# A change to a kernel

A Trainium2 kernel in Tile for eight cores. Each change is traced through the code before it is run; then its result is given, and at the end why.

## The inputs

From the reference program:

~~~python
D_MODEL = 1024
BATCH = 1
SEQ = 2048
DEPTH = 1
MIX_WIDTH = D_MODEL
ATT_WIDTH = MIX_WIDTH // 2
CONV_WIDTH = MIX_WIDTH - ATT_WIDTH
ATT_HEADS = 4
ATT_DH = ATT_WIDTH // (2 * ATT_HEADS)
ATT_VH = 2 * ATT_DH
CONV_GROUPS = 8
CONV_K = 3
D_FF = ((8 * D_MODEL // 3 + 255) // 256) * 256
N_BUCKETS = 32
MAX_DISTANCE = 128
Q_BLOCK = 128
EPS = 1e-6
IN_WIDTH = 3 * ATT_WIDTH + 3 * CONV_WIDTH
kernel_name = 'hybrid_diffattn_shortconv_encoder'
_drawn_inputs = setup_float32
def setup_float32(seed: int = 0) -> dict:
    key = jax.random.key(0)
    ks = jax.random.split(key, 20)
    f32 = jnp.float32
    nrm = lambda k, shape, scale: jax.random.normal(k, shape, f32) * scale
    return {
        'x': jax.random.normal(ks[0], (BATCH, SEQ, D_MODEL), f32),
        'norm_mix_g': 1.0 + nrm(ks[1], (DEPTH, D_MODEL), 0.02),
        'w_in': nrm(ks[2], (DEPTH, D_MODEL, IN_WIDTH), D_MODEL ** -0.5),
        'lambda_q1': nrm(ks[3], (DEPTH, ATT_DH), 0.1),
        'lambda_k1': nrm(ks[4], (DEPTH, ATT_DH), 0.1),
        'lambda_q2': nrm(ks[5], (DEPTH, ATT_DH), 0.1),
        'lambda_k2': nrm(ks[6], (DEPTH, ATT_DH), 0.1),
        'subln_g': 1.0 + nrm(ks[7], (DEPTH, ATT_VH), 0.02),
        'rel_bias': nrm(ks[8], (N_BUCKETS, ATT_HEADS), 0.5),
        'conv_w': nrm(ks[9], (DEPTH, CONV_K, CONV_WIDTH), CONV_K ** -0.5),
        'w_out': nrm(ks[10], (DEPTH, MIX_WIDTH, D_MODEL), MIX_WIDTH ** -0.5),
        'norm_ffn_g': 1.0 + nrm(ks[11], (DEPTH, D_MODEL), 0.02),
        'w_gate': nrm(ks[12], (DEPTH, D_MODEL, D_FF), D_MODEL ** -0.5),
        'w_up': nrm(ks[13], (DEPTH, D_MODEL, D_FF), D_MODEL ** -0.5),
        'w_down': nrm(ks[14], (DEPTH, D_FF, D_MODEL), D_FF ** -0.5),
        'final_g': 1.0 + nrm(ks[15], (D_MODEL,), 0.02),
    }
def setup_float32(seed=0):
    import zlib
    import numpy as np
    out = dict(_drawn_inputs(seed))
    spreads = {}
    factors = {'lambda_q1': 4.691,
     'lambda_k1': 3.414,
     'lambda_q2': 8.0,
     'subln_g': 5.848,
     'norm_ffn_g': 4.87,
     'final_g': 2.859}
    for name, (base, spread) in spreads.items():
        noise = np.random.default_rng([zlib.crc32(name.encode()), seed]).standard_normal(out[name].shape)
        drawn = base * np.exp(spread * noise) if base else spread * noise
        out[name] = __import__('jax').numpy.asarray(drawn.astype(out[name].dtype))
    for name, factor in factors.items():
        out[name] = (out[name] * factor).astype(out[name].dtype)
    return out
def setup_inputs():
    return {k: jnp.asarray(v).astype(jnp.bfloat16) for k, v in setup_float32(0).items()}
~~~

## The kernel

This version passes the check below. Parts that the changes do not touch are left out, as marked.

~~~python
import math
from contextlib import ExitStack
import numpy as np
import ml_dtypes
import concourse.bass as bass
import concourse.tile as tile
from concourse import mybir
from concourse.bass_isa import ReduceOp
from concourse.libnrt import PhysicalAddress, get_dma_mask_from_physical, logical_to_physical_core_id
F32 = mybir.dt.float32
BF = mybir.dt.bfloat16
ACT = mybir.ActivationFunctionType
OP = mybir.AluOpType
AX = mybir.AxisListType
ET = mybir.EngineType
D, S, R = 1024, 2048, 256
H, NF, DFF = 4, 22, 2816
EPS = 1e-6
VP = 130
VO, QO, NO, CW = R, R + 2 * VP, 2 * R + 2 * VP, 2 * R + 2 * VP + 4
SAFE = 56.0
EVERY = [list(range(8))]
def input_shard_spec():
    return {}
def _bucket(rel):
    n_half, max_exact = 16, 8
    ret = np.where(rel > 0, n_half, 0).astype(np.int32)
    n = np.abs(rel).astype(np.int32)
    nf = np.maximum(n, 1).astype(np.float32)
    large = max_exact + (
        np.log(nf / np.float32(max_exact)) / np.float32(math.log(128 / max_exact)) * np.float32(n_half - max_exact)
    ).astype(np.int32)
    large = np.minimum(large, n_half - 1)
    return ret + np.where(n < max_exact, n, large)
# ... lines 35 to 49 left out
def kernel(tc, ins, outs):
    nc = tc.nc
    out = outs[0][:]
    ins = {k: v[:] for k, v in ins.items()}
# ... lines 54 to 56 left out
    ident_d = nc.inline_tensor(np.eye(128, dtype=np.float32).astype(ml_dtypes.bfloat16), name="ident")
    scratch = nc.dram_tensor("bias_rows", [128, 512], BF)
# ... lines 59 to 63 left out
    base = (pid // 4) * 4
    with ExitStack() as st:
        cp = st.enter_context(tc.sbuf_pool(name="const", bufs=1))
        wp = st.enter_context(tc.sbuf_pool(name="wts", bufs=10))
        ps = st.enter_context(tc.psum_pool(name="ps", bufs=3))
# ... lines 69 to 72 left out
        x_sb = cp.tile([128, 2, D], BF, name="x_sb")
        xh = wk.tile([2, D], BF, name="xh", tag="oz")
        core = cp.tile([128, 32], F32, name="core")
        ident = cp.tile([128, 128], BF, name="ident")
        vec = ap.tile([32, 128], BF, name="vec")
        relb = cp.tile([32, 1], BF, name="relb")
        far = cp.tile([128, 2], BF, name="far")
        onehot = ap.tile([32, 512], BF, name="onehot")
        relrow = cp.tile([1, 32], BF, name="relrow")
        lam_v = ap.tile([128, 4, 64], BF, name="lam_v")
        fg = cp.tile([128, D], BF, name="fg")
        for rt in range(2):
# ... lines 85 to 87 left out
        def load_w(src):
            t = wp.tile([128, 8, 512], BF, name="w", tag="w")
            nc.sync.dma_start(out=t[:, :, : src.shape[-1]], in_=src)
            return t
# ... lines 92 to 102 left out
        def big():
            return ps.tile([128, 2, 512], F32, name="s", tag="s")
        def bank(i):
            return ps.tile([128, 512], F32, name=f"acc{i}", tag=f"acc{i}", bufs=1)
        warm = wk.tile([128, 512], BF, name="warm", tag="sg")
        nc.vector.memset(warm[:], 0.0)
        def busy(n):
            wps = bank(1)
            for _ in range(n):
                nc.tensor.matmul(wps[:], warm[:, 0:128], warm[:], start=True, stop=True)
# ... lines 113 to 120 left out
        mhalf = cp.tile([128, 2], F32, name="mhalf")
        nc.gpsimd.memset(mhalf[:], -0.5)
        ones = cp.tile([128, 1], BF, name="ones")
        nc.gpsimd.memset(ones[:], 1.0)
        euler = cp.tile([128, 1], F32, name="euler")
        nc.gpsimd.memset(euler[:], math.e)
        def rstd_of(dst, a, b, p=128):
            m = wk.tile([128, 1], F32, name="m", tag="m", bufs=4)
            nc.vector.scalar_tensor_tensor(out=m[:p, :], in0=a, scalar=EPS, in1=b, op0=OP.add, op1=OP.add)
            return nc.gpsimd.tensor_tensor(out=dst, in0=m[:p, :], in1=mhalf[:p, 0:1], op=OP.pow)
        def sq_act(src, acc_out, n=D):
            s_ = wk.tile([128, 512], BF, name="sqa", tag="sqa")
            nc.scalar.activation(s_[: src.shape[0], : src.shape[1]], src, ACT.Square, scale=n**-0.5, accum_out=acc_out)
        def sq_dve(src, acc_out, n=D):
            s_ = wk.tile([128, 512], BF, name="sqd", tag="sqd")
            nc.vector.scalar_tensor_tensor(
                out=s_[: src.shape[0], : src.shape[1]], in0=src, scalar=1.0 / n, in1=src, op0=OP.mult, op1=OP.mult,
                accum_out=acc_out,
            )
        ss = cp.tile([128, 3, 2], F32, name="ss")
        rstd = cp.tile([128, 4], F32, name="rstd")
        u = wk.tile([128, 2, D], BF, name="u", tag="P")
        uh = wk.tile([2, D], BF, name="uh", tag="oz")
        uT = ap.tile([128, 8, R + 2], BF, name="uT")
        gm = cp.tile([128, 32], F32, name="gm")
        def norm_sums(rt):
            sq_act(x_sb[:, rt, 0:512], ss[:, rt, 0:1])
            sq_dve(x_sb[:, rt, 512:1024], ss[:, rt, 1:2])
            rstd_of(rstd[:, rt : rt + 1], ss[:, rt, 0:1], ss[:, rt, 1:2])
        def norm_T(rt):
            nc.vector.tensor_scalar_mul(u[:, rt, :], x_sb[:, rt, :], rstd[:, rt : rt + 1])
            tp = ps.tile([128, 8, 128], BF, name="tp", tag="s")
            for t in range(8):
                nc.tensor.transpose(tp[:, t, :], u[:, rt, t * 128 : (t + 1) * 128], ident[:])
            return tp
        def norm_g(rt, tp):
            for a in (0, 4):
                nc.vector.tensor_tensor(
                    out=uT[:, a : a + 4, 1 + rt * 128 : 1 + (rt + 1) * 128],
                    in0=tp[:, a : a + 4, :],
                    in1=gm[:, a : a + 4].unsqueeze(2).to_broadcast([128, 4, 128]),
                    op=OP.mult,
                )
        vps = ps.tile([128, 32], BF, name="vps", tag="s")
# ... lines 165 to 179 left out
        def after_norms(ins_):
            tc.add_manual_dep(
                ins_.ins, halo_pow.ins.name,
                mybir.DependencyInfo(mybir.DependencyClass.NoSync, mybir.DependencyReason.DATA), reason="norms first",
            )
        kv = wk.tile([128, 8, CW], BF, name="kv", tag="P")
        kva = ap.tile([128, 8, CW], BF, name="kva")
# ... lines 187 to 190 left out
        for rt in range(2):
# ... lines 192 to 199 left out
        for hp in range(2):
            if hp == 1:
                rows = ap.tile([128, 512], BF, name="rows")
# ... lines 203 to 206 left out
                W = ap.tile([128, 384], BF, name="W")
# ... lines 208 to 210 left out
                hps = ps.tile([128, 64], BF, name="hps", tag="acc0", bufs=1)
                tph = hps[:, 0:16].rearrange("p (t i) -> p t i", t=8)
                vps = hps[:, 32:64]
                for t in range(8):
                    nc.tensor.transpose(tph[:, t, :], uh[:, t * 128 : (t + 1) * 128], ident[0:2, 0:2])
                nc.tensor.transpose(vps[:, 0:29], vec[0:29, :], ident[0:29, 0:29])
                for i, col in ((0, 0), (1, R + 1)):
                    nc.vector.tensor_tensor(
                        out=uT[:, :, col : col + 1], in0=tph[:, :, i : i + 1], in1=gm[:, 0:8].unsqueeze(2), op=OP.mult
                    )
                nc.vector.tensor_copy(out=gm[:, 8:29], in_=vps[:, 8:29])
            p_ = big()
            for i in range(2):
                h = hp * 2 + i
                for t in range(8):
                    nc.tensor.matmul(
                        p_[:, i, 0:R], w_q[:, t, h * 128 : (h + 1) * 128], uT[:, t, 1 : R + 1], start=t == 0, stop=t == 7
                    )
            for d, eng in ((0, nc.scalar.mul), (1, nc.vector.tensor_scalar_mul)):
                eng(ks[:, d, hp * 2 : hp * 2 + 2, QO : QO + R], p_[:, :, 0:R], 0.125)
        oa = [ap.tile([128, 8, 128], F32, name=f"oa{rt}") for rt in range(2)]
        sqs = oa[0][:].rearrange("p s r -> p (s r)").bitcast(BF).rearrange("p (j h r) -> p j h r", j=2, h=H)
        for j, o_ in ((0, 0), (1, QO)):
            nc.gpsimd.tensor_tensor(
                out=sqs[:, j], in0=ks[:, 0, :, o_ : o_ + R], in1=ks[:, 0, :, o_ : o_ + R], op=OP.mult
            )
        fb = cp.tile([128, 2], F32, name="fb")
        dfar = cp.tile([128, 1], F32, name="dfar")
        nb = cp.tile([128, 5], F32, name="nb")
        farb = cp.tile([128, 16], F32, name="farb")
        lc = cp.tile([128, 1], F32, name="lc")
        nc.vector.tensor_copy(out=fb[:], in_=far[:])
        nc.vector.tensor_sub(dfar[:], fb[:, 0:1], fb[:, 1:2])
        nc.vector.tensor_scalar(
            out=farb[:], in0=core[:, 0:16], scalar1=dfar[:], scalar2=fb[:, 1:2], op0=OP.mult, op1=OP.add
        )
        nc.vector.tensor_scalar_mul(nb[:, 4:5], fb[:, 1:2], -1.0)
        for i, col in ((0, 0), (2, 1)):
            nc.vector.tensor_scalar(
                out=nb[:, i : i + 2], in0=core[:, 16 + i : 18 + i], scalar1=fb[:, col : col + 1], scalar2=-1.0,
                op0=OP.mult, op1=OP.mult,
            )
        lp = cp.tile([128, 2, 64], F32, name="lp")
        ls = cp.tile([128, 2], F32, name="ls")
        nlam = cp.tile([128, 1], F32, name="nlam")
        nc.vector.tensor_mul(lp[:, 0, :], lam_v[:, 0, :], lam_v[:, 1, :])
        nc.vector.tensor_mul(lp[:, 1, :], lam_v[:, 2, :], lam_v[:, 3, :])
        nc.vector.tensor_reduce(out=ls[:], in_=lp[:], axis=AX.X, op=OP.add)
        lim = cp.tile([1, 2], F32, name="lim")
        nc.vector.tensor_reduce(out=lim[:, 0:1], in_=relrow[:], axis=AX.X, op=OP.max)
        nc.vector.tensor_reduce(out=lim[:, 1:2], in_=relrow[:], axis=AX.X, op=OP.min)
        nc.vector.scalar_tensor_tensor(
            out=lim[:, 0:1], in0=lim[:, 1:2], scalar=-1.0, in1=lim[:, 0:1], op0=OP.mult, op1=OP.max
        )
        nc.vector.tensor_scalar(out=lim[:, 0:1], in0=lim[:, 0:1], scalar1=-2.0, scalar2=SAFE, op0=OP.mult, op1=OP.add)
        nc.vector.tensor_scalar_max(lim[:, 0:1], lim[:, 0:1], 0.0)
        nc.vector.tensor_mul(lim[:, 1:2], lim[:, 0:1], lim[:, 0:1])
        nc.vector.tensor_scalar_mul(gm[:, 29:30], gm[:, 28:29], 0.8)
        for rt in range(2):
            p_ = big()
            for t in range(8):
                nc.tensor.matmul(
                    p_[:, 0, :], uT[:, t, 1 + rt * 128 : 129 + rt * 128], w_v[:, t, :], start=t == 0, stop=t == 7
                )
            for d, eng in ((0, nc.scalar.copy), (1, nc.vector.tensor_copy)):
                eng(
                    out=ks[:, d, :, VO + rt * VP : VO + rt * VP + 128],
                    in_=p_[:, 0, :].rearrange("p (h e) -> p h e", h=H),
                )
        norms = ps.tile([128, H, 2, 2], F32, name="norms", tag="acc0", bufs=1)
        for h in range(H):
            for j in range(2):
                for rt in range(2):
                    nc.tensor.matmul(
                        norms[:, h, j, rt : rt + 1], sqs[:, j, h, rt * 128 : (rt + 1) * 128], ones[:], start=True, stop=True
                    )
        nc.vector.tensor_copy(
            out=ks[:, :, :, NO : NO + 4].rearrange("p d h (j t) -> p d h j t", j=2),
            in_=norms[:].unsqueeze(1).to_broadcast([128, 2, H, 2, 2]),
        )
        with tc.collective(replica_groups=EVERY, shared_outs=[kva[:]], sems=1) as cc:
            inc = cc.remote_dma_broadcast_einops(
                kva[:], kv[:], remote_sem=cc.sems[0], rearrange="R p S f -> S p R f"
            )
            cc.wait_inc(cc.sems[0], inc, acquire=[kva[:]])
        trigger = cc.last_trigger.ins
        def gate(dma):
            tc.add_manual_dep(
                dma.ins, trigger.name,
                mybir.DependencyInfo(mybir.DependencyClass.Sync, mybir.DependencyReason.DATA), reason="behind the gather",
            )
        w_bg = wp.tile([128, 8, 512], BF, name="w", tag="w")
# ... lines 303 to 308 left out
        for i in range(6):
            sl = slice(i * 512, min(DFF, (i + 1) * 512))
            w_g.append(load_w(wgr[:, :, sl]))
            w_u.append(load_w(wur[:, :, sl]))
        wdr = w_down.rearrange("(t p) n -> p t n", p=128)
        w_d = []
        for i in range(6):
            t = wp.tile([128, 4, D], BF, name="w", tag="w")
            n = min(4, NF - 4 * i)
            nc.sync.dma_start(out=t[:, :n, :], in_=wdr[:, 4 * i : 4 * i + n, :])
            w_d.append(t)
        gate(nc.gpsimd.dma_start(out=fg[:], in_=ins["final_g"].unsqueeze(0).to_broadcast([128, D])))
        mixT = cp.tile([128, 8, R], BF, name="mixT")
        c4 = cp.tile([128, 4, R], F32, name="c4", tag="x1")
        for ct in range(4):
            if ct == 1:
                expW = ap.tile([128, 384], BF, name="expW")
                EP = ap.tile([128, 2, 128], BF, name="EP")
                EN = ap.tile([128, 2, 128], BF, name="EN")
                nc.scalar.activation(expW[:], W[:], ACT.Exp, bias=nb[:, 4:5])
                nc.scalar.activation(lc[:], dfar[:], ACT.Exp)
                for a in range(2):
                    nc.scalar.activation(EP[:, a, :], W[:, 256:384], ACT.Exp, bias=nb[:, a : a + 1], scale=core[:, 16 + a : 17 + a])
                    nc.scalar.activation(EN[:, a, :], W[:, 0:128], ACT.Exp, bias=nb[:, 2 + a : 3 + a], scale=core[:, 18 + a : 19 + a])
                nc.scalar.activation(ls[:], ls[:], ACT.Exp)
                E = ap.tile([128, 2, 2, 2, 2, 128], BF, name="E")
                after_norms(nc.gpsimd.memset(E[:], 1.0))
                for rt in range(2):
                    for sl in range(2):
                        for kt in range(2):
                            for m in range(2):
                                b = 2 * sl + kt - 2 * m - rt
                                dst = E[:, rt, sl, kt, m, :]
                                if abs(b) <= 1:
                                    nc.gpsimd.tensor_copy(out=dst, in_=expW[:, (1 - b) * 128 : (2 - b) * 128])
                                elif b < 0:
                                    nc.gpsimd.tensor_copy(out=dst, in_=lc[:].to_broadcast([128, 128]))
            p_ = big()
            for half, w_ in ((0, w_cg), (1, w_hv)):
                for t in range(8):
                    nc.tensor.matmul(
                        p_[:, half, 0 : R + 2], w_[:, t, ct * 128 : (ct + 1) * 128], uT[:, t, :], start=t == 0, stop=t == 7
                    )
            if ct == 2:
                n8 = cp.tile([128, 2], BF, name="n8")
                nc.vector.tensor_reduce(
                    out=n8[:], in_=kva[:, :, NO : NO + 4].rearrange("p r (j t) -> p j r t", j=2), axis=AX.XY, op=OP.max
                )
                nmx = ps.tile([1, 2, 128], F32, name="nmx", tag="acc0", bufs=1)
                for j in range(2):
                    nc.tensor.matmul(nmx[:, j, :], n8[:, j : j + 1], ident[:], start=True, stop=True)
                most = cp.tile([1, 3], F32, name="most")
                safe = cp.tile([1, 1], mybir.dt.int32, name="safe")
                nc.vector.tensor_reduce(out=most[:, 0:2], in_=nmx[:], axis=AX.X, op=OP.max)
                nc.vector.tensor_mul(most[:, 2:3], most[:, 0:1], most[:, 1:2])
                nc.vector.tensor_tensor(out=safe[:], in0=most[:, 2:3], in1=lim[:, 1:2], op=OP.is_le)
                qT = ap.tile([128, 2, 4, 128], BF, name="qT")
                nc.vector.tensor_copy(
                    out=qT[:].rearrange("p t m r -> p m t r"),
                    in_=kva[:, bass.ds(base, 4), QO : QO + R].rearrange("p m (t r) -> p m t r", t=2),
                )
            cg = wk.tile([128, R + 2], F32, name="cg", tag="cg")
            g_ = wk.tile([128, R + 2], F32, name="g_", tag="g_")
            nc.scalar.copy(out=cg[:], in_=p_[:, 0, 0 : R + 2])
            nc.vector.tensor_mul(g_[:], cg[:], p_[:, 1, 0 : R + 2])
            nc.scalar.mul(c4[:, ct, :], g_[:, 0:R], gm[:, 16 + ct : 17 + ct])
            for k in (1, 2):
                nc.vector.scalar_tensor_tensor(
                    out=c4[:, ct, :], in0=g_[:, k : k + R], scalar=gm[:, 16 + 4 * k + ct : 17 + 4 * k + ct],
                    in1=c4[:, ct, :], op0=OP.mult, op1=OP.add,
                )
        nc.vector.tensor_sub(nlam[:], ls[:, 1:2], ls[:, 0:1])
        nc.vector.tensor_scalar_add(nlam[:], nlam[:], -(0.8 - 0.6))
        ot = [ap.tile([128, 8, 128], F32, name=f"ot{rt}") for rt in range(2)]
        for rt in range(2):
            after_norms(nc.gpsimd.memset(ot[rt][:], 0.0))
        def guarded():
            S2 = [wk.tile([128, 4, 2, 512], F32, name="S2", tag="P") for _ in range(2)]
            ea = oa[0]
            pbuf = oa[1][:].rearrange("p s r -> p (s r)").bitcast(BF).rearrange("p (i c k) -> p i c k", i=2, c=2)
            mx = wk.tile([128, 2, 256], F32, name="mx", tag="oz")
            zs = wk.tile([128, 2, 256], F32, name="zs", tag="oz")
            ed = wk.tile([128, 128], F32, name="ed", tag="sqa")
            o2 = wk.tile([128, 256], F32, name="o2", tag="o")
            r2 = wk.tile([128, 256], F32, name="r2", tag="o")
            for rt in range(2):
                for sl in range(2):
                    for kt in range(2):
                        for m in range(2):
                            b = 2 * sl + kt - 2 * m - rt
                            dst = ea[:, sl * 4 + kt * 2 + m, :]
                            if abs(b) <= 1:
                                nc.gpsimd.tensor_scalar(
                                    out=dst, in0=W[:, (1 - b) * 128 : (2 - b) * 128], scalar1=fb[:, 1:2], scalar2=None,
                                    op0=OP.subtract,
                                )
                            elif b < 0:
                                nc.gpsimd.tensor_copy(out=dst, in_=dfar[:].to_broadcast([128, 128]))
                            else:
                                nc.gpsimd.memset(dst, 0.0)
                for a in range(2):
                    w0, col, i = (256, 16 + a, a) if rt == 0 else (0, 18 + a, 2 + a)
                    nc.gpsimd.tensor_scalar(
                        out=ed[:], in0=W[:, w0 : w0 + 128], scalar1=core[:, col : col + 1], scalar2=nb[:, i : i + 1],
                        op0=OP.mult, op1=OP.add,
                    )
                    for r in range(8):
                        s_ = big()
                        for kt in range(2):
                            for c in range(2):
                                nc.tensor.matmul(
                                    s_[:, c, kt * R : (kt + 1) * R],
                                    kva[c * 64 : (c + 1) * 64, r, kt * 128 : (kt + 1) * 128],
                                    qT[c * 64 : (c + 1) * 64, rt, 2 * a : 2 * a + 2, :].rearrange("p m r -> p (m r)"),
                                    start=True, stop=True,
                                )
                        nc.vector.tensor_scalar_add(S2[r // 4][:, r % 4], s_[:], farb[:, a * 8 + r : a * 8 + r + 1])
                    for h in range(2):
                        for c in range(2):
                            own = S2[h][:, 2 * a : 2 * a + 2, c, :]
                            nc.vector.scalar_tensor_tensor(
                                out=own, in0=ea[:].rearrange("p (s f) r -> p s (f r)", s=2),
                                scalar=core[:, 21 + h : 22 + h], in1=own, op0=OP.mult, op1=OP.add,
                            )
                        t = (4 * h + 2 * a + (7 if rt == 0 else 2)) % 8
                        edge = S2[t // 4][:, t % 4, :, 256:384] if rt == 0 else S2[t // 4][:, t % 4, :, 128:256]
                        nc.vector.scalar_tensor_tensor(
                            out=edge, in0=ed[:].unsqueeze(1).to_broadcast([128, 2, 128]), scalar=core[:, 21 + h : 22 + h],
                            in1=edge, op0=OP.mult, op1=OP.add,
                        )
                    def over_keys(dst, op, red):
                        for h in range(2):
                            for c in range(2):
                                nc.vector.tensor_reduce(
                                    out=(dst if h == 0 else zs if dst is mx else mx)[:, c, :],
                                    in_=S2[h][:, :, c, :].rearrange("p r (k q) -> p q r k", k=2), axis=AX.XY, op=op,
                                )
                        nc.vector.tensor_tensor(out=dst[:], in0=mx[:], in1=zs[:], op=op)
                        other = zs if dst is mx else mx
                        nc.gpsimd.partition_all_reduce(other[:], dst[:], 128, red)
                        return other
                    top = over_keys(mx, OP.max, ReduceOp.max)
                    for h in range(2):
                        for kt in range(2):
                            part = S2[h][:, :, :, kt * 256 : (kt + 1) * 256]
                            nc.gpsimd.tensor_tensor(
                                out=part, in0=part, in1=top[:].unsqueeze(1).to_broadcast([128, 4, 2, 256]), op=OP.subtract
                            )
                        flat = S2[h][:].rearrange("p r c k -> p (r c k)")
                        nc.gpsimd.tensor_tensor(out=flat, in0=euler[:].to_broadcast([128, 4096]), in1=flat, op=OP.pow)
                    tot = over_keys(mx, OP.add, ReduceOp.add)
                    op_ = bank(0)
                    for r in range(8):
                        pb = pbuf[:, r % 2]
                        nc.gpsimd.tensor_copy(out=pb, in_=S2[r // 4][:, r % 4])
                        for kt in range(2):
                            nc.tensor.matmul(
                                op_[:].rearrange("p (c q) -> p c q", c=2), kva[:, r, VO + kt * VP : VO + kt * VP + 128],
                                pb[:, :, kt * 256 : (kt + 1) * 256], start=r == 0 and kt == 0, stop=r == 7 and kt == 1,
                            )
                    nc.vector.reciprocal(tot[:], tot[:])
                    nc.vector.tensor_tensor(out=mx[:], in0=op_[:].rearrange("p (c q) -> p c q", c=2), in1=tot[:], op=OP.mult)
                    nc.vector.scalar_tensor_tensor(
                        out=o2[:], in0=mx[:, 1, :], scalar=nlam[:, 0:1], in1=mx[:, 0, :], op0=OP.mult, op1=OP.add
                    )
                    nc.vector.tensor_mul(mx[:, 0, :], o2[:], o2[:])
                    nc.gpsimd.partition_all_reduce(r2[:], mx[:, 0, :], 128, ReduceOp.add)
                    nc.vector.tensor_scalar(out=r2[:], in0=r2[:], scalar1=1.0 / 128, scalar2=EPS, op0=OP.mult, op1=OP.add)
                    nc.gpsimd.tensor_tensor(out=r2[:], in0=r2[:], in1=mhalf[:, 0:1].to_broadcast([128, 256]), op=OP.pow)
                    nc.vector.tensor_mul(o2[:], o2[:], r2[:])
                    nc.vector.tensor_scalar_mul(
                        ot[rt][:, bass.ds(base + 2 * a, 2), :], o2[:].rearrange("p (m r) -> p m r", m=2), gm[:, 29:30]
                    )
            for kt in range(2):
                nc.gpsimd.memset(kva[:, :, VO + kt * VP : VO + kt * VP + 128], 0.0)
            for t, v in ((qT, 0.0), (farb, 0.0), (E, 1.0), (EP, 1.0), (EN, 1.0)):
                nc.gpsimd.memset(t[:], v)
        ok = nc.values_load(safe[:], engines=[ET.PE, ET.DVE, ET.Pool], min_val=0, max_val=1)
        with tc.If(ok < 1):
            guarded()
        def scores(rt, a, r, P):
            s_ = big()
            for kt in range(2):
                for c in range(2):
                    nc.tensor.matmul(
                        s_[:, c, kt * R : (kt + 1) * R],
                        kva[c * 64 : (c + 1) * 64, r, kt * 128 : (kt + 1) * 128],
                        qT[c * 64 : (c + 1) * 64, rt, 2 * a : 2 * a + 2, :].rearrange("p m r -> p (m r)"),
                        start=True,
                        stop=True,
                    )
            nc.scalar.activation(P[:, r, :, :], s_[:], ACT.Exp, bias=farb[:, a * 8 + r : a * 8 + r + 1])
        def near(rt, a, P):
            own = P[:, bass.ds(base + 2 * a, 2), :, :]
            e = E[:, rt].rearrange("p s k m r -> p s (k m r)").unsqueeze(2).to_broadcast([128, 2, 2, 512])
            nc.vector.tensor_tensor(out=own, in0=own, in1=e, op=OP.mult)
            if rt == 0:
                edge, tab = P[:, bass.ds((base + 2 * a + 7) % 8, 1), :, 256:384], EP
            else:
                edge, tab = P[:, bass.ds((base + 2 * a + 2) % 8, 1), :, 128:256], EN
            edge = edge.rearrange("p o c q -> p (o c) q")
            nc.vector.tensor_tensor(
                out=edge, in0=edge, in1=tab[:, a, :].unsqueeze(1).to_broadcast([128, 2, 128]), op=OP.mult
            )
        def values(r, m, P, acc):
            for kt in range(2):
                first, last = r == 0 and kt == 0, r == 7 and kt == 1
                for c in range(2):
                    nc.tensor.matmul(
                        acc[m][:, c * 129 : (c + 1) * 129],
                        P[:, r, c, kt * R + m * 128 : kt * R + (m + 1) * 128],
                        kva[:, r, VO + kt * VP : VO + kt * VP + 129],
                        start=first and c == 0,
                        stop=last,
                        skip_group_check=True,
                    )
        def evac(acc):
            oz = wk.tile([128, 2, 2, 129], F32, name="oz", tag="oz")
            for m in range(2):
                nc.vector.tensor_copy(out=oz[:, m], in_=acc[m][:, 0:258].rearrange("p (c e) -> p c e", c=2))
            return [oz[:, m] for m in range(2)]
        def combine(ozs):
            n = len(ozs)
            z = wk.tile([128, 2, 2], F32, name="z", tag="z")
            o = wk.tile([128, 2, 128], F32, name="o", tag="o")
            so = wk.tile([128, 2], F32, name="so", tag="so")
            so2 = wk.tile([128, 2], F32, name="so2", tag="so2")
            for m, oz in enumerate(ozs):
                nc.vector.reciprocal(z[:, m, :], oz[:, :, 128])
            nc.vector.tensor_scalar_mul(z[:, 0:n, 1], z[:, 0:n, 1], nlam[:, 0:1])
            for m, oz in enumerate(ozs):
                nc.vector.tensor_scalar_mul(o[:, m, :], oz[:, 0, 0:128], z[:, m, 0:1])
# ... lines 541 to 544 left out
            nc.vector.tensor_scalar_add(so2[:, 0:n], so[:, 0:n], EPS)
            nc.gpsimd.tensor_tensor(out=so2[:, 0:n], in0=so2[:, 0:n], in1=mhalf[:, 0:n], op=OP.pow)
            return [(o[:, m, :], so2[:, m : m + 1]) for m in range(n)]
        def to_out(rt, a, res):
            an = wk.tile([128, 2, 128], BF, name="an", tag="an")
            tp = ps.tile([128, 2, 128], BF, name="tpa", tag="s")
            for m, (o, r_) in enumerate(res):
                nc.vector.tensor_scalar_mul(an[:, m, :], o, r_)
                nc.tensor.transpose(tp[:, m, :], an[:, m, :], ident[:])
            dst = ot[rt][:, bass.ds(base + 2 * a, 2), :]
            nc.vector.scalar_tensor_tensor(
                out=dst, in0=tp[:], scalar=gm[:, 29:30], in1=dst, op0=OP.mult, op1=OP.add
            )
        swap_scope = ExitStack()
# ... lines 559 to 561 left out
        def exchange(rt):
            inc = swap.remote_dma_broadcast_einops(
                oa[rt][:], ot[rt][:], remote_sem=swap.sems[rt], rearrange="R p S f -> S p R f"
            )
            swap.wait_inc(swap.sems[rt], inc, acquire=[oa[rt][:]])
        def receive(rt):
            nc.vector.tensor_copy(out=mixT[:, 0:4, rt * 128 : (rt + 1) * 128], in_=oa[rt][:, bass.ds(base, 4), :])
        passes = [(0, 0), (0, 1), (1, 0), (1, 1)]
        plan = [(), (0, 1, 2), (3, 4, 5), (6, 7)]
        Pp = resp = None
        bgp = [bank(0), bank(1)]
        for n, (rt, a) in enumerate(passes):
            P = wk.tile([128, 8, 2, 512], BF, name="P", tag="P")
            acc = None
            for g in range(4):
                for r in (2 * g, 2 * g + 1):
                    scores(rt, a, r, P)
                if n == 0:
                    for ct in ((), (0,), (1, 2), (3,))[g]:
                        for t in range(8):
                            nc.tensor.matmul(
                                bgp[ct // 2][:, ct % 2 * R : (ct % 2 + 1) * R], w_bg[:, t, ct * 128 : (ct + 1) * 128],
                                uT[:, t, 1 : R + 1], start=t == 0, stop=t == 7,
                            )
                else:
                    if g == 1:
                        acc = [bank(0), bank(1)]
                    for r in plan[g]:
                        for m in range(2):
                            values(r, m, Pp, acc)
                    if g == 2 and resp is not None:
                        to_out(*passes[n - 2], resp)
                        if n == 3:
                            exchange(0)
            if n == 0:
                for i in range(2):
                    nc.vector.tensor_mul(
                        mixT[:, 4 + 2 * i : 6 + 2 * i, :], c4[:, 2 * i : 2 * i + 2, :],
                        bgp[i][:].rearrange("p (c r) -> p c r", c=2),
                    )
# ... lines 602 to 609 left out
        x1 = cp.tile([128, 2, D], F32, name="x1", tag="x1")
        zT = cp.tile([128, 8, R], BF, name="zT")
        hid = cp.tile([128, NF, R], BF, name="hid")
        po = [None, None]
        nc.scalar.activation(lc[:], mhalf[:, 0:1], ACT.Silu)
        def proj(rt, es, first, last):
            if first:
                po[rt] = big()
            for n in range(2):
                for i, e in enumerate(es):
                    nc.tensor.matmul(
                        po[rt][:, n, :], mixT[:, e, rt * 128 : (rt + 1) * 128], w_o[n][:, e, :],
                        start=first and i == 0, stop=last and i == len(es) - 1,
                    )
        def residual(rt):
            for n in range(2):
                sl = slice(n * 512, (n + 1) * 512)
                nc.vector.tensor_tensor(out=x1[:, rt, sl], in0=po[rt][:, n, :], in1=x_sb[:, rt, sl], op=OP.add)
                sq_act(x1[:, rt, sl], ss[:, rt, n : n + 1])
            rstd_of(rstd[:, rt : rt + 1], ss[:, rt, 0:1], ss[:, rt, 1:2])
        def scale(rt):
            u2 = wk.tile([128, D], BF, name="u2", tag="P")
            nc.vector.tensor_scalar_mul(u2[:, 0:512], x1[:, rt, 0:512], rstd[:, rt : rt + 1])
            nc.scalar.mul(u2[:, 512:1024], x1[:, rt, 512:1024], rstd[:, rt : rt + 1])
            return u2
        def turn(u2):
            tp = ps.tile([128, 8, 128], BF, name="tp2", tag="s")
            for t in range(8):
                nc.tensor.transpose(tp[:, t, :], u2[:, t * 128 : (t + 1) * 128], ident[:])
            return tp
        def gain(rt, tp):
            for a in (0, 4):
                nc.vector.tensor_tensor(
                    out=zT[:, a : a + 4, rt * 128 : (rt + 1) * 128],
                    in0=tp[:, a : a + 4, :],
                    in1=gm[:, 8 + a : 12 + a].unsqueeze(2).to_broadcast([128, 4, 128]),
                    op=OP.mult,
                )
        def ffn_mm(fs, c0, c1):
            n, w = len(fs), c1 - c0
            p_ = big()
            for half, wl in ((0, w_g), (1, w_u)):
                for i, f in enumerate(fs):
                    w_, o_ = wl[f // 4], (f % 4) * 128
                    for t in range(8):
                        nc.tensor.matmul(
                            p_[:, half, i * w : (i + 1) * w], w_[:, t, o_ : o_ + 128], zT[:, t, c0:c1],
                            start=t == 0, stop=t == 7,
                        )
            return p_, fs, c0, c1
        def glu(args):
            p_, fs, c0, c1 = args
            n, w = len(fs), c1 - c0
            sg = wk.tile([128, 512], BF, name="sg", tag="sg")
            nc.scalar.activation(sg[:, 0 : n * w], p_[:, 0, 0 : n * w], ACT.Silu)
            nc.vector.tensor_tensor(
                out=hid[:, fs[0] : fs[0] + n, c0:c1], in0=sg[:, 0 : n * w].rearrange("p (a b) -> p a b", a=n),
                in1=p_[:, 1, 0 : n * w].rearrange("p (a b) -> p a b", a=n), op=OP.mult,
            )
        def early(f):
            return ffn_mm((f, f + 1), 0, 128)
        proj(0, (4, 5, 6, 7), True, False)
        proj(0, (0, 1, 2, 3), False, True)
        residual(0)
        acc = [bank(0), bank(1)]
        av = [acc[m][:, 0:258].rearrange("p (c e) -> p c e", c=2) for m in range(2)]
        for r in range(8):
            values(r, 0, Pp, acc)
        to_out(1, 0, resp)
        u2 = scale(0)
        for r in range(8):
            values(r, 1, Pp, acc)
# ... lines 682 to 709 left out
        sa.close()
        wk = st.enter_context(tc.sbuf_pool(name="work2", bufs=2, reuse_waits="tile"))
        for f in range(12, NF, 2):
            glu(ffn_mm((f, f + 1), 0, R))
        og = out[0].rearrange("(r t p) d -> t p r d", r=8, t=2)
        shapes = [([128, 8, 512], BF), ([128, 8, 258], F32)] * 2
        got = [wk.tile(sh, dt, name=f"got{k}", bufs=1) for k, (sh, dt) in enumerate(shapes)]
        send = [wk.tile([128, sh[2]], dt, name=f"send{k}", bufs=1) for k, (sh, dt) in enumerate(shapes)]
        full = [wk.tile([128, 8, D], BF, name=f"full{rt}", bufs=1) for rt in range(2)]
# ... lines 719 to 739 left out
        def finish(rt, slots):
            for r in slots:
                left = send[2 * rt][:] if r == 0 else got[2 * rt][:, r, :]
                right = send[2 * rt + 1] if r == 0 else got[2 * rt + 1][:, r]
                by = right[:, 256:257]
                nc.vector.tensor_scalar_mul(full[rt][:, r, 0:512], left, by)
                nc.vector.tensor_scalar_mul(full[rt][:, r, 512:1024], right[:, 0:256].bitcast(BF), by)
            a, b = slots[0], slots[-1] + 1
            eng = nc.sync if slots[0] in (0, 3) else nc.scalar
            eng.dma_start(out=og[rt][:, a:b], in_=full[rt][:, a:b, :])
        def finish_all(rt):
            with tc.If(pid == 0):
                for slots in ((0,), (1, 2), (3, 4), (5, 6, 7)):
                    finish(rt, slots)
        for rt in range(2):
            x2 = wk.tile([128, D], F32, name="x2", tag="x2")
# ... lines 756 to 775 left out
~~~

## The check

Each version is built for the chip and then run in the instruction-level simulator with its race detector on. The run must end, and the outputs must be finite and agree with the reference within bounds. A version can fail by a data race, a semaphore race, a deadlock, NaN or inf, wrong values, a read of memory that it has not written, or a refusal by the build. The simulator fills memory that was never written with NaN and refuses most reads of bytes that still belong to an earlier tile. Tile gives a tile its slot at its first write; tiles of one tag take their slots in the order in which the code first writes them, while other ready work may be reordered; a deadlock over slots is found when the kernel is built. The race detector takes semaphore waits and drains, with what follows from them, as order. Queue order serves between TensorE's matmuls and transposes, except in the row-tile case below; on another engine it does not order a compute instruction's write after an earlier compute instruction's read, whatever the distance. It also counts as data races, when nothing orders them, two engines on one PSUM bank and 32-partition quadrant, reads included; two matmuls from different row tiles of one tiling mode into one bank and quadrant; and two Pool instructions in which different Q7 cores both read or both write the same 16 partitions, the cores being counted from each operand's start partition. A wait on an engine's compute instruction covers its earlier compute instructions. Most reads of SBUF or PSUM bytes last written under another tensor's name are refused, padding included.

## Change 1, to the kernel above

~~~diff
--- before.py
+++ after.py
@@ -318,67 +318,58 @@
             nc.sync.dma_start(out=t[:, :n, :], in_=wdr[:, 4 * i : 4 * i + n, :])
             w_d.append(t)
         gate(nc.gpsimd.dma_start(out=fg[:], in_=ins["final_g"].unsqueeze(0).to_broadcast([128, D])))
+        nc.scalar.activation(ls[:], ls[:], ACT.Exp)
+        nc.scalar.activation(lc[:], dfar[:], ACT.Exp)
+        nc.vector.tensor_sub(nlam[:], ls[:, 1:2], ls[:, 0:1])
+        nc.vector.tensor_scalar_add(nlam[:], nlam[:], -(0.8 - 0.6))
+        expW = ap.tile([128, 384], BF, name="expW")
+        EP = ap.tile([128, 2, 128], BF, name="EP")
+        EN = ap.tile([128, 2, 128], BF, name="EN")
         mixT = cp.tile([128, 8, R], BF, name="mixT")
         c4 = cp.tile([128, 4, R], F32, name="c4", tag="x1")
-        for ct in range(4):
-            if ct == 1:
-                expW = ap.tile([128, 384], BF, name="expW")
-                EP = ap.tile([128, 2, 128], BF, name="EP")
-                EN = ap.tile([128, 2, 128], BF, name="EN")
-                nc.scalar.activation(expW[:], W[:], ACT.Exp, bias=nb[:, 4:5])
-                nc.scalar.activation(lc[:], dfar[:], ACT.Exp)
-                for a in range(2):
-                    nc.scalar.activation(EP[:, a, :], W[:, 256:384], ACT.Exp, bias=nb[:, a : a + 1], scale=core[:, 16 + a : 17 + a])
-                    nc.scalar.activation(EN[:, a, :], W[:, 0:128], ACT.Exp, bias=nb[:, 2 + a : 3 + a], scale=core[:, 18 + a : 19 + a])
-                nc.scalar.activation(ls[:], ls[:], ACT.Exp)
-                E = ap.tile([128, 2, 2, 2, 2, 128], BF, name="E")
-                after_norms(nc.gpsimd.memset(E[:], 1.0))
-                for rt in range(2):
-                    for sl in range(2):
-                        for kt in range(2):
-                            for m in range(2):
-                                b = 2 * sl + kt - 2 * m - rt
-                                dst = E[:, rt, sl, kt, m, :]
-                                if abs(b) <= 1:
-                                    nc.gpsimd.tensor_copy(out=dst, in_=expW[:, (1 - b) * 128 : (2 - b) * 128])
-                                elif b < 0:
-                                    nc.gpsimd.tensor_copy(out=dst, in_=lc[:].to_broadcast([128, 128]))
+        def conv_mm(ct):
             p_ = big()
             for half, w_ in ((0, w_cg), (1, w_hv)):
                 for t in range(8):
                     nc.tensor.matmul(
                         p_[:, half, 0 : R + 2], w_[:, t, ct * 128 : (ct + 1) * 128], uT[:, t, :], start=t == 0, stop=t == 7
                     )
-            if ct == 2:
-                n8 = cp.tile([128, 2], BF, name="n8")
-                nc.vector.tensor_reduce(
-                    out=n8[:], in_=kva[:, :, NO : NO + 4].rearrange("p r (j t) -> p j r t", j=2), axis=AX.XY, op=OP.max
-                )
-                nmx = ps.tile([1, 2, 128], F32, name="nmx", tag="acc0", bufs=1)
-                for j in range(2):
-                    nc.tensor.matmul(nmx[:, j, :], n8[:, j : j + 1], ident[:], start=True, stop=True)
-                most = cp.tile([1, 3], F32, name="most")
-                safe = cp.tile([1, 1], mybir.dt.int32, name="safe")
-                nc.vector.tensor_reduce(out=most[:, 0:2], in_=nmx[:], axis=AX.X, op=OP.max)
-                nc.vector.tensor_mul(most[:, 2:3], most[:, 0:1], most[:, 1:2])
-                nc.vector.tensor_tensor(out=safe[:], in0=most[:, 2:3], in1=lim[:, 1:2], op=OP.is_le)
-                qT = ap.tile([128, 2, 4, 128], BF, name="qT")
-                nc.vector.tensor_copy(
-                    out=qT[:].rearrange("p t m r -> p m t r"),
-                    in_=kva[:, bass.ds(base, 4), QO : QO + R].rearrange("p m (t r) -> p m t r", t=2),
-                )
+            return p_
+        def conv_taps(ct, p_):
             cg = wk.tile([128, R + 2], F32, name="cg", tag="cg")
             g_ = wk.tile([128, R + 2], F32, name="g_", tag="g_")
             nc.scalar.copy(out=cg[:], in_=p_[:, 0, 0 : R + 2])
             nc.vector.tensor_mul(g_[:], cg[:], p_[:, 1, 0 : R + 2])
-            nc.scalar.mul(c4[:, ct, :], g_[:, 0:R], gm[:, 16 + ct : 17 + ct])
+            nc.vector.tensor_scalar_mul(c4[:, ct, :], g_[:, 0:R], gm[:, 16 + ct : 17 + ct])
             for k in (1, 2):
                 nc.vector.scalar_tensor_tensor(
                     out=c4[:, ct, :], in0=g_[:, k : k + R], scalar=gm[:, 16 + 4 * k + ct : 17 + 4 * k + ct],
                     in1=c4[:, ct, :], op0=OP.mult, op1=OP.add,
                 )
-        nc.vector.tensor_sub(nlam[:], ls[:, 1:2], ls[:, 0:1])
-        nc.vector.tensor_scalar_add(nlam[:], nlam[:], -(0.8 - 0.6))
+        conv_taps(0, conv_mm(0))
+        nc.scalar.activation(expW[:], W[:], ACT.Exp, bias=nb[:, 4:5])
+        for a in range(2):
+            nc.scalar.activation(EP[:, a, :], W[:, 256:384], ACT.Exp, bias=nb[:, a : a + 1], scale=core[:, 16 + a : 17 + a])
+            nc.scalar.activation(EN[:, a, :], W[:, 0:128], ACT.Exp, bias=nb[:, 2 + a : 3 + a], scale=core[:, 18 + a : 19 + a])
+        cp1 = conv_mm(1)
+        n8 = cp.tile([128, 2], BF, name="n8")
+        nc.vector.tensor_reduce(
+            out=n8[:], in_=kva[:, :, NO : NO + 4].rearrange("p r (j t) -> p j r t", j=2), axis=AX.XY, op=OP.max
+        )
+        nmx = ps.tile([1, 2, 128], F32, name="nmx", tag="acc0", bufs=1)
+        for j in range(2):
+            nc.tensor.matmul(nmx[:, j, :], n8[:, j : j + 1], ident[:], start=True, stop=True)
+        most = cp.tile([1, 3], F32, name="most")
+        safe = cp.tile([1, 1], mybir.dt.int32, name="safe")
+        nc.vector.tensor_reduce(out=most[:, 0:2], in_=nmx[:], axis=AX.X, op=OP.max)
+        nc.vector.tensor_mul(most[:, 2:3], most[:, 0:1], most[:, 1:2])
+        nc.vector.tensor_tensor(out=safe[:], in0=most[:, 2:3], in1=lim[:, 1:2], op=OP.is_le)
+        qT = ap.tile([128, 2, 4, 128], BF, name="qT")
+        nc.vector.tensor_copy(
+            out=qT[:].rearrange("p t m r -> p m t r"),
+            in_=kva[:, bass.ds(base, 4), QO : QO + R].rearrange("p m (t r) -> p m t r", t=2),
+        )
+        cp2 = conv_mm(2)
         ot = [ap.tile([128, 8, 128], F32, name=f"ot{rt}") for rt in range(2)]
         for rt in range(2):
             after_norms(nc.gpsimd.memset(ot[rt][:], 0.0))
@@ -481,11 +472,23 @@
                     )
             for kt in range(2):
                 nc.gpsimd.memset(kva[:, :, VO + kt * VP : VO + kt * VP + 128], 0.0)
-            for t, v in ((qT, 0.0), (farb, 0.0), (E, 1.0), (EP, 1.0), (EN, 1.0)):
+            for t, v in ((qT, 0.0), (farb, 0.0), (expW, 1.0), (lc, 1.0), (EP, 1.0), (EN, 1.0)):
                 nc.gpsimd.memset(t[:], v)
         ok = nc.values_load(safe[:], engines=[ET.PE, ET.DVE, ET.Pool], min_val=0, max_val=1)
         with tc.If(ok < 1):
             guarded()
+        E = ap.tile([128, 2, 2, 2, 2, 128], BF, name="E")
+        after_norms(nc.gpsimd.memset(E[:], 1.0))
+        for rt in range(2):
+            for sl in range(2):
+                for kt in range(2):
+                    for m in range(2):
+                        b = 2 * sl + kt - 2 * m - rt
+                        dst = E[:, rt, sl, kt, m, :]
+                        if abs(b) <= 1:
+                            nc.gpsimd.tensor_copy(out=dst, in_=expW[:, (1 - b) * 128 : (2 - b) * 128])
+                        elif b < 0:
+                            nc.gpsimd.tensor_copy(out=dst, in_=lc[:].to_broadcast([128, 128]))
         def scores(rt, a, r, P):
             s_ = big()
             for kt in range(2):
@@ -576,6 +579,12 @@
             for g in range(4):
                 for r in (2 * g, 2 * g + 1):
                     scores(rt, a, r, P)
+                    if n == 0 and r == 0:
+                        conv_taps(1, cp1)
+                    if n == 0 and r == 1:
+                        conv_taps(2, cp2)
+                if n == 0 and g == 0:
+                    conv_taps(3, conv_mm(3))
                 if n == 0:
                     for ct in ((), (0,), (1, 2), (3,))[g]:
                         for t in range(8):
~~~

### Trace

1. The diff, hunk by hunk.
 - Hunk 1, top: `ls` and `lc` exponentials and the two `nlam` lines move ahead of the convolution. `expW`, `EP`, `EN` get their tile calls there.
 - Hunk 1, middle: the `ct` loop becomes `conv_mm` (tag "s" PSUM tile) and `conv_taps` (`cg`, `g_`, `c4`). The first tap moves from `nc.scalar.mul` to `nc.vector.tensor_scalar_mul`.
 - Hunk 1, end: group 0 runs at once. `cp1 = conv_mm(1)` and `cp2 = conv_mm(2)` are written before the `If` and kept. The safety block (`n8`, `nmx`, `safe`, `qT`) sits between them.
 - Hunk 2: `guarded` resets `expW` and `lc` instead of `E`. `E` is built after the `If`.
 - Hunk 3: taps 1, 2 and all of group 3 run inside pass 0, g == 0.

2. Lambda first. `nc.vector.tensor_reduce(out=ls[:], ...)` precedes the new `nc.scalar.activation(ls[:], ls[:], ACT.Exp)`, and `nlam` reads `ls` after that. `dfar` is written by `tensor_sub` before `lc` reads it. The value is still exp(ls1) − exp(ls0) − 0.2, and `guarded` and `combine` read `nlam` later. Every byte has a writer under its own name.

3. Tables. `expW` reads `W` and `nb[:, 4:5]`. `EP` and `EN` read `nb[:, 0:4]` and `core[:, 16:20]`, with the same slices as before. Only their place in the code changes. `W` is written in the hp == 1 block, partly left out, before any of these reads.

4. Convolution operands. `p_` is [128, 2, 512] fp32, 4 KiB per partition, two banks. Each half writes 258 columns into its own bank. `nc.scalar.copy` reads half 0, while `nc.vector.tensor_mul` reads half 1 and takes `cg` from SBUF, so it has one PSUM input, within the limit the Trainium skill's PSUM page gives for VectorE. The new `tensor_scalar_mul` has `g_` in SBUF, a [128, 1] fp32 scalar from `gm`, and fp32 `c4` out. That is legal, and the dependency on `g_` and then on `c4` is a tracked one between tile accesses.

5. Does every part of `c4` get written before use? `conv_taps(0, ...)` comes before the `If`. At n = 0, r = 0 group 1 follows, at r = 1 group 2, and after the r loop at g = 0 group 3. `mixT[:, 4 + 2 * i : 6 + 2 * i, :]` reads `c4` after g = 3. All four groups precede it, so nothing unwritten is read. `x1`, sharing tag "x1", is first written much later.

6. PSUM slots, the serious question. `ps` has three "s" slots (6 banks) plus `acc0` and `acc1`, 8 banks in all. Before the `If`: group 0 takes a slot and its taps finish with it; `cp1` and `cp2` take slots whose last reads lie after the `If`. That leaves one slot for `guarded`. Does each `s_ = big()` there need a second one? Its four matmuls fill it, then `nc.vector.tensor_scalar_add(S2[r // 4][:, r % 4], s_[:], ...)` is its only reader. The next `s_` takes the freed slot. For r = 4 and r = 7 alike, the wait is on an instruction inside the same block, never on `conv_taps(1)`. A fixed rotation over three slots would hit `cp1`; slots here come from a free pool, so a held slot is simply not on offer. `op_ = bank(0)` is a separate bank.

7. The same count after the `If`. `scores(0, 0, 0)` uses the third slot. `conv_taps(1, cp1)` needs no new PSUM and frees one. `scores(0, 0, 1)` takes any slot freed by the first exponential or by those taps. `conv_taps(2, cp2)` frees another. `conv_mm(3)` then takes a slot and its taps release it. From r = 2 three slots rotate as usual. No instruction waits on one that is behind it in the order of first writes.

8. Tag `acc0`: `norms`, then `nmx`, then `guarded`'s `bank(0)`, then `bgp[0]`. `norms` is read by the copy to `ks` before the collective; `nmx` is read by the max reduction before `safe`. The order of these has not changed.

9. Weight slots. `w_cg` and `w_hv` are now held until `conv_mm(3)`, past the `If`, with 10 slots in tag "w". Loads of `w_g`, `w_u` and `w_d` are coded before the `If`. Does a load that needs a slot freed only after the `If` close a cycle? There are 18 of them, beyond `w_bg` and the earlier weights. The `w_d` loads necessarily wait for slots that `ffn_mm` frees in the later phases, so that queue already extends past the `If`. `conv_mm(3)` needs `uT`, `w_cg`, `w_hv` and an "s" slot, none of which comes from a later sync load. `scores` needs `kva`, `qT` and `farb`. Some of the loads are merely later; no cycle forms.

10. Fallback values. If `guarded` runs, the old code set `E` to 1. Now `expW` and `lc` are set to 1, and the later build copies them into `E` after `memset(E[:], 1.0)`, so every block is 1. `guarded` itself reads `W` and `dfar`, never `expW`, `lc` or `E`, so the reset damages nothing. `near` then multiplies by 1, and `P` is exp(0) with zeroed values.

11. `E` when the branch is not taken: for b = 0, `expW[:, 128:256]`; b = 1 gives 0:128; b = −1 gives 256:384; b < −1 gives `lc`; b > 1 stays 1. This is the earlier rule. Is the memset ordered before the copies on Pool? Both start at partition 0, so each Q7 core touches its own 16 partitions, and Tile tracks the overlapping writes. The first reader, `near`, is a VectorE instruction on `E[:, rt]`, also tracked.

12. `lc` is overwritten later by `nc.scalar.activation(lc[:], mhalf[:, 0:1], ACT.Silu)`. That write on ScalarE follows the Pool reads for `E` in code order, a tracked write after read. `after_norms` on the late `memset` names `halo_pow`, an earlier Pool instruction: the edge points backwards.

13. Engines in the branch. `values_load` covers PE, DVE and Pool; `guarded` issues nothing on ScalarE. The new resets are `nc.gpsimd.memset` on SBUF tiles that ScalarE wrote earlier, the same kind of tracked dependency as `EP`. The later readers of `expW` and `lc` building `E` are Pool copies.

14. Names: `cp1` and `cp2` do not shadow `cp`. `guarded` no longer mentions `E`, and `near` runs after `E` exists. No new SBUF tile is added, so the space sum is unchanged.

15. Weighing. The riskiest new access is the pair `cp1`, `cp2` held in PSUM across `guarded`; the single remaining slot is recycled through `tensor_scalar_add` within the block, which closes it. The held `w_cg` and `w_hv` come second and close through step 9. No fault was reached, so the forecast is that the version passes, with a small residue for a slot deadlock at build.

Verdict before the run: it passes the check (chance of passing: 83 in 100).

### Result

The version deadlocked.

~~~text
concourse.bass_interp.DeadlockException: Deadlock detected!
Tile s_606 (needed by I-589, BassTileConditionalBlock from kernel.py::478) is waiting for a slot of tag 's' (without tag= or offset=, a tile's tag is its name) of pool 'ps' (bufs=3); only 2 of that tag's slots are held (by s_527, s_556), but this control-flow block can't start until as many are free as its body uses.
Tile w_462 (needed by I-463, InstDMACopy from kernel.py::90) is waiting for a slot of tag 'w' (without tag= or offset=, a tile's tag is its name) of pool 'wts' (bufs=10); all of that tag's slots are held by w_167, w_337, w_446, w_448, w_450, w_452, w_454, w_456, w_458, w_460.
If the tiles on a line above must be live at the same time, raise bufs= for their tag or give some of them another tag.
Core 0, ins I-465, InstDMACopy from kernel.py::90 deadlocked waiting for instruction I-463, InstDMACopy from kernel.py::90 to start in instruction I-465
Core 0, ins I-467, InstDMACopy from kernel.py::90 deadlocked waiting for instruction I-465, InstDMACopy from kernel.py::90 to start in instruction I-467
Core 0, ins I-477, InstDMACopy from kernel.py::318 deadlocked waiting for instruction I-475, InstDMACopy from kernel.py::90 to start in instruction I-477
Core 0, ins I-479, InstDMACopy from kernel.py::318 deadlocked waiting for instruction I-477, InstDMACopy from kernel.py::318 to start in instruction I-479
Core 0, ins I-481, InstDMACopy from kernel.py::318 deadlocked waiting for instruction I-479, InstDMACopy from kernel.py::318 to start in instruction I-481
Core 0, ins I-483, InstDMACopy from kernel.py::318 deadlocked waiting for instruction I-481, InstDMACopy from kernels/kernel.p
~~~

## Trying a fix

The first line says that the conditional block `I-589`, the `If` around `guarded`, waits for tag `s` of pool `ps`: `bufs=3`, with 2 slots held by `s_527` and `s_556`. `cp1 = conv_mm(1)` and `cp2 = conv_mm(2)` take those slots before the `If`, and their reads in `conv_taps` follow it. The block must have all slots that its body uses before it starts; its repeated `s_ = big()` needs more than the one left, so recycling inside does not help. The taps wait behind the block. The `w_462` line is likely a consequence: `w_cg` and `w_hv` are released by `conv_mm(3)`, also behind it. The last line is cut. A repair can free `guarded` of tag `s`. Draining the taps earlier would undo the change; one-bank `acc1` tiles, idle there, do not.

~~~diff
--- before.py
+++ after.py
@@ -405,14 +405,14 @@
                     )
                     for r in range(8):
-                        s_ = big()
-                        for kt in range(2):
-                            for c in range(2):
+                        for c in range(2):
+                            s_ = bank(1)
+                            for kt in range(2):
                                 nc.tensor.matmul(
-                                    s_[:, c, kt * R : (kt + 1) * R],
+                                    s_[:, kt * R : (kt + 1) * R],
                                     kva[c * 64 : (c + 1) * 64, r, kt * 128 : (kt + 1) * 128],
                                     qT[c * 64 : (c + 1) * 64, rt, 2 * a : 2 * a + 2, :].rearrange("p m r -> p (m r)"),
                                     start=True, stop=True,
                                 )
-                        nc.vector.tensor_scalar_add(S2[r // 4][:, r % 4], s_[:], farb[:, a * 8 + r : a * 8 + r + 1])
+                            nc.vector.tensor_scalar_add(S2[r // 4][:, r % 4, c], s_[:], farb[:, a * 8 + r : a * 8 + r + 1])
                     for h in range(2):
                         for c in range(2):
~~~

The branch now uses only `acc0` and `acc1`, one slot each, so the two held `s` tiles no longer block it. Two 256-column products fill one bank exactly. The row tiles `c == 0` and `c == 1` now share a bank, but the second tile waits for the VectorE read of the first. No PSUM bank is added. What remains is a fault hidden by the deadlock, in the weight queue or in the late build of `E`; neither shows a cycle. Chance of passing: 85 in 100.

The patched version passed the check.

The run confirms that removing tag "s" from `guarded` ends both waits; it does not show whether the branch ran, and the patched version was not run on a chip. The patch cures the fault. It gives up overlap in the fallback: each half's products wait for VectorE's read. "uses only `acc0` and `acc1`" holds for `ps`; `wk` tags are used too. "would undo the change": earlier taps for groups 1 and 2 undo only part.

## Why change 1 failed

A Tile `If` starts as one unit, and by the message it waits until its body's whole slot demand for a tag is free, although the body could recycle one slot. The exact count is not printed, but it is two or three: the one free slot was not enough, and the kernel before the change passes with `bufs=3`, so it is not the number of `big()` calls. Before the change, each convolution tile was read inside the `ct` loop, so none was held at the `If`. Weight loads still waiting there are no cycle of their own: the passing version keeps `conv_mm(3)` behind the block.

On a chip. The build stops while the instructions are being ordered, so no program exists and nothing reaches a chip.

The trace in hindsight. Step 6 went wrong. It found the right place, then closed it with "The next `s_` takes the freed slot". That took slots to be claimed one tile at a time inside the block. Printed code showed the risk: `with tc.If(ok < 1):` encloses repeated `big()` calls, while the last reads of `cp1` and `cp2` stand after it. The body's whole slot demand had to be compared with the slots free at entry. The exact reservation rule appears only in the message.

Step 7's "No instruction waits on one that is behind it" falls with it: the block waits on the taps behind it. Step 15 named the riskiest pair correctly, then closed it on the same assumption. Step 9's conclusion that the weight loads close no cycle holds: they appear in the message, but the patched version leaves their order as it was and passes.

To carry over. When a change keeps tiles of any pool live across a Tile `If` whose body uses the same tag, compare the slots of that tag free at entry with what the body needs of it as a whole. The block starts as one unit, so reads that are ordered after it cannot free a slot for it, and a body whose code could recycle one slot may still need more than one free before it starts.
